# A change to a kernel

A Trainium2 kernel in raw Bass. Each change is traced through the code before it is run; then its result is given, and at the end why.

## The inputs

From the reference program:

~~~python
D_MODEL = 2048
BATCH = 1
SEQ = 512
DEPTH = 1
GMLP_CHUNK = 128
GMLP_GROUPS = 4
GMLP_GROUP_DIM = 128
GMLP_WIDTH = GMLP_GROUPS * GMLP_GROUP_DIM
DN_HEADS = 8
DN_HEAD_DIM = 128
DN_WIDTH = DN_HEADS * DN_HEAD_DIM
DN_CONV = 4
DN_CHUNK = 64
XA_HEADS = 4
XA_HEAD_DIM = 128
XA_WIDTH = XA_HEADS * XA_HEAD_DIM
N_MEM = 256
MIX_WIDTH = GMLP_WIDTH + DN_WIDTH + XA_WIDTH
EPS = 1e-6
SEG_WIDTHS = (GMLP_WIDTH, GMLP_WIDTH, GMLP_WIDTH,
              DN_WIDTH, DN_WIDTH, DN_WIDTH, DN_WIDTH, DN_HEADS, DN_HEADS,
              XA_WIDTH, XA_WIDTH)
IN_WIDTH = sum(SEG_WIDTHS)
SPLIT_POINTS = tuple(sum(SEG_WIDTHS[:i + 1]) for i in range(len(SEG_WIDTHS) - 1))
CHUNK = 64
Q_BLOCK = 128
HEAD_DIM = 128
D_MIX = D_MODEL
D_SB = D_MIX // 2
D_CH = D_MIX - D_SB
N_HEADS_SB = D_SB // HEAD_DIM
N_HEADS_CH = D_CH // HEAD_DIM
LEFT_CHUNKS = 8
BAND = LEFT_CHUNKS + 1
REL_CLIP = 256
N_REL = REL_CLIP + CHUNK
D_IN = 4 * D_SB + 4 * D_CH
NORM_EPS = 1e-6
NEG_BIG = -1e30
def setup_inputs(seed=0):
    out = dict(first_inputs(seed))
    for name, value in second_inputs(seed + 1).items():
        if name != "x":
            out[name + "_2"] = value
    return out
def setup_inputs(seed=0):
    import zlib
    import numpy as np
    out = dict(_drawn_inputs(seed))
    spreads = {}
    factors = {'gmlp_ln_g': 4.169,
     'gmlp_ln_b': 3.996,
     'gmlp_bs': 3.055,
     'mem_norm_g': 8.0,
     'norm_g_2': 6.546,
     'q_norm_g_2': 8.0,
     'k_norm_g_2': 8.0,
     'rel_bias_2': 8.0}
    for name, (base, spread) in spreads.items():
        noise = np.random.default_rng([zlib.crc32(name.encode()), seed]).standard_normal(out[name].shape)
        drawn = base * np.exp(spread * noise) if base else spread * noise
        out[name] = __import__('jax').numpy.asarray(drawn.astype(out[name].dtype))
    for name, factor in factors.items():
        out[name] = (out[name] * factor).astype(out[name].dtype)
    return out
~~~

## The kernel

This version passes the check below. Parts that the changes do not touch are left out, as marked.

~~~python
from contextlib import ExitStack
import numpy as np
import concourse.bass as bass
from concourse import mybir
P = 128
S = 512
D = 2048
KT = D // P
NB = S // P
EPS = 1e-6
SCALE = float(P) ** -0.5
NEG = -1e30
GM, DN, XA, MEM = 4, 8, 4, 256
# ... lines 14 to 19 left out
U_DN = U_X + 2 * XA
U_ZU = U_DN + 4 * DN
U_O1 = U_ZU + 2 * GM
U_D2 = U_O1 + KT
U_O2 = U_D2 + 8 * DN
U_END = U_O2 + KT
# ... lines 26 to 33 left out
C_LN, C_MEM, C_FIN, C_LN2 = 0, KT, 2 * KT, 3 * KT
# ... lines 35 to 39 left out
C_ALL = C_EVEN + LEVELS
# ... lines 41 to 47 left out
        self.eng, self.sem, self.base, self.n = eng, sem, 0, 0
# ... lines 49 to 58 left out
def build(nc, w, w_ab, xT, memT, rows_in, consts, negatives, params, ws_t, bs_b, ln_rows, rel, x1_dram, rows_dram, outT):
    with ExitStack() as ctx:
# ... lines 61 to 65 left out
        raw = [sb(f"raw{i}", [P, KT * P]) for i in range(2)]
        w_hi = [sb(f"w_hi{i}", [P, KT * P], F32R) for i in range(2)]
        w_lo = [sb(f"w_lo{i}", [P, KT * P], F32R) for i in range(2)]
# ... lines 69 to 78 left out
        par = sb("par", [P, C_ALL])
# ... lines 80 to 86 left out
        pb = [ctx.enter_context(nc.psum_tensor(f"pb{i}", [P, S], F32)) for i in range(6)]
# ... lines 88 to 90 left out
        Y, E, SS, SQ = tl(0), tl(1), tl(2), tl(3)
# ... lines 92 to 108 left out
        LB, SPB, WB = (scratch[:, i * S:i * S + NB * (NB + 1) // 2 * P] for i in (9, 12, 15))
# ... lines 110 to 117 left out
        MEMRAW, XR = tl(4, 8), tl(15)
# ... lines 119 to 136 left out
        AB = 2 * DN
        def pair(a, two):
            return a.rearrange("p (r two t) -> p r two t", two=2, t=P)[:, :, two, :]
        def turned(a):
            return pair(a, 1)[:, :, ::-1]
# ... lines 142 to 148 left out
        def bits(base, k):
            return par[:, base + k:base + k + 1]
# ... lines 151 to 155 left out
        def v3(a):
            return a.rearrange("p (c t) -> p c t", t=P)
        UP = [0, 512, 896, 1152]
        UN = [S - P * b for b in range(NB)]
# ... lines 160 to 169 stand in the diff
            dn_y dn_sig dn_s dn_sq dn_sl dn_ss dn_r dn_n
            rows_t rows_out rows_in eg kb dec_in dec_e kk at ai tp kbg m_lvl y_ps yt u_ps u_sb w_ps xy
            ks_ps vd vn_ps vn o_ps s_ps st o_sq o_sl o_ss o_r qg
# ... lines 173 to 179 stand in the diff
        @block.sync
        def _(sp):
            def load(u, slot):
                sp.dma_start(raw[slot][:, :], w[u]).then_inc(sem[f"w_in{slot}"], 16)
            def piece(u, f, n=1):
                c = slice(f * S, (f + n) * S)
                return sp.dma_start(raw[u][:, c], w[u][:, c])
            def mem(k, n, done):
                m = slice(k * MEM, (k + n) * MEM)
                sp.dma_start(MEMRAW[:, m], memT[:, m]).then_inc(sem[done], 16)
            piece(0, 0).then_inc(sem["early_in0"], 16)
            mem(0, 2, "par_in")
            mem(2, 2, "mem_in1")
            for f in (1, 2, 3):
                piece(0, f).then_inc(sem[f"early_in{f}"], 16)
            piece(1, 0).then_inc(sem["next_in"], 16)
            mem(4, 4, "mem_in2")
            piece(1, 1, 3).then_inc(sem["w_in1"], 16)
            mem(8, 4, "mem_in3")
            for u in (2, 3):
                sp.wait_ge(sem["hi"], 4 * (u - 1))
                sp.wait_ge(sem["lo"], 4 * (u - 1))
                load(u, u % 2)
                if u == 2:
                    mem(12, 4, "mem_in4")
            with sp.Fori(1, U_END // 2 - 1) as i:
                for slot in range(2):
                    sp.wait_ge(sem["hi"], 8 * i + 4 * slot + 4)
                    sp.wait_ge(sem["lo"], 8 * i + 4 * slot + 4)
                    load(2 * i + 2 + slot, slot)
            sp.wait_ge(sem["evac"], U_O2 + KT)
            sp.dma_start(outT[KT - 1], blk(OUTS, NB, NB)).then_inc(sem["par_in"], 16)
            sp.wait_ge(sem["par_in"], 48)
        @block.gpsimd
        def _(pool):
            def rows(h):
                for j, row in enumerate((GROW, BROW)):
# ... lines 217 to 221 left out
            def x_rows(i):
                if i >= 2:
                    pool.wait_ge(sem["row_sq"], i - 1)
# ... lines 225 to 229 left out
            pool.dma_start(WAB, w_ab).then_inc(sem["wab_in"], 16)
# ... lines 231 to 249 left out
            for j in range(2):
                for q in range(NB):
                    t = slice(q * 32, (q + 1) * 32)
# ... lines 253 to 256 left out
            def head(h, last=False):
                pool.wait_ge(sem["at"], h + 1)
                for k in range(LEVELS):
                    if k >= 2:
                        pool.wait_ge(sem["xy"], LEVELS * h + k - 1)
                    nc.gpsimd.tensor_tensor(v3(blk(ML, NB * (k % 2), 2)), pair(AT, 0),
                                            C[f"level{k}"].rearrange("p (c t) -> p c t", c=1).broadcast_to([P, 2, P]),
# ... lines 264 to 270 left out
            with pool.Fori(0, DN - 1) as h:
# ... lines 272 to 277 left out
            with pool.Fori(0, KT // 2 - 1) as i:
# ... lines 279 to 286 left out
            pool.dma_start(BIAS, rel[0]).then_inc(sem["b_bias"], 16)
            with pool.Fori(1, DN) as h:
                pool.wait_ge(sem["b_add"], NB * h)
                pool.dma_start(BIAS, rel[h]).then_inc(sem["b_bias"], 16)
# ... lines 291 to 298 stand in the diff
            pool.wait_ge(sem["evac"], U_O2 + KT - 1)
            pool.dma_start(outT[KT - 2], blk(OUTS, 0, NB)).then_inc(sem["o2_st0"], 16)
            for s in range(2):
                pool.wait_ge(sem[f"o2_st{s}"], 8 * KT - 16 * s)
        @block.scalar
        def _(act):
            st = Steps(act, sem["act_steps"])
            A = nc.scalar.activation
            def hi(u, slot, mid=None):
                act.wait_ge(sem[f"w_in{slot}"], 8 * u + 8 * slot)
                act.wait_ge(sem["unit"], u - 1)
                for q in range(4):
                    c = slice(q * S, (q + 1) * S)
                    A(w_hi[slot][:, c], raw[slot][:, c], ACT.Copy).then_inc(sem["hi"], 1)
                    if mid and q == 0:
                        mid()
            def sigmoid(ready, n, done):
                act.wait_ge(sem[ready], n)
                st.then(A(E, SS, ACT.Exp, scale=-1.0))
                st.then(A(E, E, ACT.Ln, bias=1.0))
                A(E, E, ACT.Exp, scale=-1.0).then_inc(sem[done], 1)
# ... lines 320 to 322 left out
            def rsqrt(dst, src, scale, ready, n, done):
                act.wait_ge(sem[ready], n)
                st.then(A(dst, src, ACT.Ln, bias=eps[:, 0:1], scale=scale))
                A(dst, dst, ACT.Exp, scale=-0.5).then_inc(sem[done], 1)
            def operand_hi(k, n=S):
                t = bass.ds(k * n, n) if not isinstance(k, int) else slice(k * n, (k + 1) * n)
                A(act_hi[:, t], big[:, t], ACT.Copy).then_inc(sem["act_hi"], 1)
            act.preload_act_table_set("natural_log_exp_and_others")
            act.dma_start(par[:, :], params).then_inc(sem["par_in"], 16)
            act.wait_ge(sem["init"], 1)
            def piece(u, f):
                c = slice(f * S, (f + 1) * S)
                A(w_hi[u][:, c], raw[u][:, c], ACT.Copy).then_inc(sem["hi"], 1)
            def mem_hi(k0, n, done, at=16):
                act.wait_ge(sem[done], at)
                for k in range(k0, k0 + n):
                    A(memory(k)[:, 0:MEM], MEMRAW[:, k * MEM:(k + 1) * MEM], ACT.Copy,
                      scale=par[:, C_MEM + k:C_MEM + k + 1]).then_inc(sem["act_hi"], 1)
# ... lines 341 to 343 left out
            mem_hi(2, 2, "mem_in1")
# ... lines 345 to 347 left out
            act.wait_ge(sem["next_in"], 16)
            piece(1, 0)
            mem_hi(4, 4, "mem_in2")
# ... lines 351 to 353 left out
            hi(2, 0, lambda: mem_hi(8, 4, "mem_in3"))
            def row_squares(i):
                t = ROW_ORDER[i]
                act.wait_ge(sem[f"slot_in{i % 2}"], 16 * (i // 2) + 16)
                A(ROWS[i % 2], ROWS[i % 2], ACT.Square, accum_out=RCOL[:, t:t + 1]).then_inc(sem["row_sq"], 1)
            def row_scales(t0, t1, n):
                act.wait_ge(sem["row_sq"], n)
                r = RCOL[:, t0:t1]
                st.then(A(r, r, ACT.Ln, bias=eps[:, 0:1], scale=1.0 / D))
                st.then(A(r, r, ACT.Exp, scale=-0.5))
                for t in range(t0, t1):
                    ins = A(blk(DIAG, t), C["ident"], ACT.Copy, scale=RCOL[:, t:t + 1])
                ins.then_inc(sem["diag"], 1)
            def x_hi(i0, i1):
                for i in range(i0, i1):
# ... lines 369 to 371 left out
                    A(act_hi[:, k * S:(k + 1) * S], big[:, k * S:(k + 1) * S], ACT.Copy,
                      scale=par[:, C_LN + k:C_LN + k + 1]).then_inc(sem["act_hi"], 1)
            hi(3, 1, lambda: mem_hi(12, 4, "mem_in4"))
            hi(4, 0)
            x_hi(0, 2)
            hi(5, 1)
            x_hi(2, 4)
            hi(6, 0)
            row_squares(0)
            hi(7, 1)
            x_hi(4, 6)
            hi(U_V, 0)
            row_squares(1)
            x_hi(6, 8)
            hi(U_V + 1, 1)
# ... lines 387 to 391 left out
            hi(U_V + 2, 0)
            x_hi(12, KT)
            act.wait_ge(sem["x_ps"], 1)
            A(XR, pb[1][:, :], ACT.Copy).then_inc(sem["x_r"], 1)
            act.wait_ge(sem["consts_in"], 64)
            A(sums[:, :], SUMS_IN, ACT.Copy)
            for i in range(XT, MT + XT):
# ... lines 399 to 405 stand in the diff
            A(gate["beta"][:, :], gate["beta"][:, :], ACT.Exp, scale=-1.0).then_inc(sem["ab_act"], 1)
            hi(U_X, U_X % 2)
            act.wait_ge(sem["ab_gc"], 1)
            A(gate["egl"][:, :], gate["a"][:, :], ACT.Exp)
            A(gate["ekd"][:, :], gate["t"][:, :], ACT.Exp).then_inc(sem["ab_e"], 1)
            def gelu(u, n):
# ... lines 412 to 414 left out
                st.then(A(E, SQ, ACT.Exp, scale=-GELU_SLOPE))
                st.then(A(E, E, ACT.Ln, bias=1.0))
                A(E, E, ACT.Exp, scale=-1.0).then_inc(sem["ge_sig"], 1)
            def v_in(c):
# ... lines 419 to 422 left out
                A(blk(GV, NB * c, NB), chunk_bank[c][:, :], ACT.Copy, scale=RCOL[:, MT + c:MT + c + 1]).then_inc(sem["evac"], 1)
# ... lines 424 to 426 left out
            def v_sig(c):
                e = blk(VTOK, NB * c, NB)
                act.wait_ge(sem["ge_t"], c + 1)
                st.then(A(e, e, ACT.Exp, scale=-GELU_SLOPE))
                st.then(A(e, e, ACT.Ln, bias=1.0))
                A(e, e, ACT.Exp, scale=-1.0).then_inc(sem["ge_sig"], 1)
            def v_var(c):
# ... lines 434 to 436 left out
                st.then(A(r, r, ACT.Ln, bias=eps[:, 0:1], scale=1.0 / (GM * P)))
                A(r, r, ACT.Exp, scale=-0.5).then_inc(sem["ln_r"], 1)
# ... lines 439 to 445 left out
            hi(U_X + 1, (U_X + 1) % 2)
# ... lines 447 to 449 left out
            with act.Fori(0, XA) as i:
                st.enter(i, 2)
                hi(2 * i + U_X + 2, U_X % 2)
                for b in range(2):
                    act.wait_ge(sem["x_max"], 2 * i + b + 1)
                    for c in (2 * b, 2 * b + 1):
                        m = slice((c % 2) * MEM, (c % 2 + 1) * MEM)
# ... lines 457 to 460 left out
                A(v3(MVH), head_values(i), ACT.Copy).then_inc(sem["x_pt"], 1)
                for b in range(2):
                    act.wait_ge(sem["x_tp"], 2 * i + b + 1)
                    A(XPH[:, b * S:(b + 1) * S], pb[2 + b][:, :], ACT.Copy).then_inc(sem["x_pt"], 1)
# ... lines 465 to 474 left out
            def level(h, k):
# ... lines 476 to 479 left out
                if k < LEVELS - 1:
                    A(UI[:, 0:P], pb[2][:, 0:P], ACT.Copy).then_inc(sem["u_sb"], 1)
                else:
                    A(UI[:, 0:P], pb[2][:, 0:P], ACT.Copy, scale=bits(C_ODD, k))
                    A(UI[:, P:2 * P], pb[2][:, 0:P], ACT.Copy, scale=bits(C_EVEN, k)).then_inc(sem["u_sb"], 1)
            def new_value(h, c):
                act.wait_ge(sem["vn_ps"], NB * h + c + 1)
                A(VN, pb[1][:, 0:P], ACT.Copy).then_inc(sem["vn"], 1)
# ... lines 488 to 575 left out
            A(E, E, ACT.Exp, scale=-1.0).then_inc(sem["ge_sig"], 1)
# ... lines 577 to 579 left out
            def o1_squares(k):
# ... lines 581 to 586 left out
                A(SS, x1, ACT.Square, scale=par[:, at(k + C_FIN)]).then_inc(sem["o1_sq"], 1)
# ... lines 588 to 593 left out
            def x1_hi(k):
                t = slice(k * S, (k + 1) * S)
                A(act_hi[:, t], big[:, t], ACT.Copy, scale=g2[:, k:k + 1]).then_inc(sem["act_hi"], 1)
# ... lines 597 to 609 left out
            def d2_head(h, last=False):
# ... lines 611 to 613 left out
                for j in range(3):
                    next_hi(j)
                    if j < 2:
                        act.wait_ge(sem["evac"], u + (j + 1))
                        A([QH, KH][j], [QA, KA][j], ACT.Copy).then_inc(sem["a_hi"], 1)
                for i, c in enumerate(reversed(range(NB))):
# ... lines 620 to 622 left out
                    st.then(A(lb, lb, ACT.Exp, scale=-1.0))
# ... lines 624 to 630 left out
                for b in range(NB):
                    act.wait_ge(sem["a_tp"], NB * h + b + 1)
                    A(WBH[:, UP[b]:UP[b] + UN[b]], pb[b][:, 0:UN[b]], ACT.Copy).then_inc(sem["a_wh"], 1)
                for j in range(2):
# ... lines 635 to 640 left out
                    A([QH, KH][j], [QB, KBN][j], ACT.Copy).then_inc(sem["b_hi"], 1)
# ... lines 642 to 647 left out
                A(VTH, pb[4][:, :], ACT.Copy).then_inc(sem["b_vh"], 1)
# ... lines 649 to 652 left out
                for b in range(NB):
                    act.wait_ge(sem["b_tp"], NB * h + b + 1)
                    A(PTH[:, UP[b]:UP[b] + UN[b]], pb[b][:, 0:UN[b]], ACT.Copy).then_inc(sem["b_pt"], 1)
# ... lines 656 to 662 left out
                if last:
                    act.wait_ge(sem["unit"], U_O2)
# ... lines 665 to 667 left out
            with act.Fori(0, DN - 1) as h:
# ... lines 669 to 671 left out
            d2_head(DN - 1, True)
            act.wait_ge(sem["mixed"], M1 + 2 * DN)
            operand_hi(KT - 1)
            with act.Fori(0, KT // 2 - 1) as i:
# ... lines 676 to 681 stand in the diff
            V = nc.vector
            def lo(u, slot, quarters=range(4)):
                for q in quarters:
                    dve.wait_ge(sem["hi"], 4 * u + (q + 1))
                    c = slice(q * S, (q + 1) * S)
                    V.tensor_tensor(w_lo[slot][:, c], raw[slot][:, c], w_hi[slot][:, c].bitcast(F32), ALU.subtract)\
                        .then_inc(sem["lo"], 1)
            def unit(u):
                dve.wait_ge(sem["unit"], u + 1)
            def operand_lo(k, before):
                t = bass.ds(k * S, S) if not isinstance(k, int) else slice(k * S, (k + 1) * S)
                dve.wait_ge(sem["act_hi"], k + (before + 1))
                V.tensor_tensor(act_lo[:, t], big[:, t], act_hi[:, t].bitcast(F32), ALU.subtract).then_inc(sem["act_lo"], 1)
            def chunks(mask):
                return mask.rearrange("p (c t) -> p c t", c=1).broadcast_to([P, NB, P])
            V.memset(eps[:, :], EPS).then_inc(sem["init"], 1)
            V.memset(WARM, 0.0).then_inc(sem["init"], 1)
            for u in range(4):
                lo(u, u % 2, (0,))
                for k in range(4 * u, 4 * u + 4):
                    dve.wait_ge(sem["act_hi"], k + 1)
                    V.scalar_tensor_tensor(memory(k)[:, MEM:S], MEMRAW[:, k * MEM:(k + 1) * MEM],
                                           par[:, C_MEM + k:C_MEM + k + 1], memory(k)[:, 0:MEM].bitcast(F32),
                                           ALU.mult, ALU.subtract).then_inc(sem["act_lo"], 1)
                lo(u, u % 2, (1, 2, 3))
            V.tensor_tensor(g2[:, :], par[:, C_FIN:C_FIN + KT], par[:, C_LN2:C_LN2 + KT], ALU.mult)
            def x_low(i):
                k = X_ORDER[i]
                t = slice(k * S, (k + 1) * S)
                dve.wait_ge(sem["act_hi"], KT + i + 1)
                V.scalar_tensor_tensor(act_lo[:, t], big[:, t], par[:, C_LN + k:C_LN + k + 1], act_hi[:, t].bitcast(F32),
                                       ALU.mult, ALU.subtract).then_inc(sem["act_lo"], 1)
            def mem_out(quad):
                for f in range(4):
                    if f < 3:
                        dve.wait_ge(sem["m_ps"], 3 * quad + f + 1)
# ... lines 718 to 721 left out
                    V.tensor_reduce(dst, mem_bank[4 * quad + f][:, :].rearrange("p (h m) -> p m h", m=MEM), AX, ALU.add)\
                        .then_inc(sem["evac"], 1)
            lo(4, 0)
# ... lines 725 to 731 stand in the diff
            lo(6, 0)
            x_low(2)
            x_low(3)
            lo(7, 1)
            x_low(4)
            x_low(5)
            lo(U_V, 0)
            mem_out(1)
            lo(U_V + 1, 1)
            for i in range(6, 12):
                x_low(i)
            lo(U_V + 2, 0)
            for i in range(12, KT):
                x_low(i)
# ... lines 746 to 752 stand in the diff
            bias8 = par[:, C_DT:C_DT + DN].rearrange("p (c h) -> p c h", c=1).broadcast_to([P, NB, DN])
            both = Y[:, 0:NB * 2 * DN].rearrange("p (c f) -> p c f", f=AB)
            st.then(V.tensor_reduce(both, pb[0][:, :].rearrange("p (c x f) -> p c f x", c=NB, f=32)[:, :, 0:AB, :], AX, ALU.add))
# ... lines 756 to 762 stand in the diff
            a8 = small[:, 0:DN].rearrange("p (c h) -> p c h", c=1).broadcast_to([P, NB, DN])
            V.scalar_tensor_tensor(gv["g"], gv["a"], -1.0, a8, ALU.mult, ALU.mult).then_inc(sem["ab_g"], 1)
            dve.wait_ge(sem["ab_act"], 3)
            st.then(V.tensor_scalar(gate["beta"][:, :], gate["beta"][:, :], 1.0, None, ALU.add))
            st.then(V.reciprocal(gate["beta"][:, :], gate["beta"][:, :]))
            dve.wait_ge(sem["ab_cum"], 1)
            n = NB * DN
            V.tensor_copy(gate["gc"][:, :], pb[0][:, 0:n])
            st.then(V.tensor_copy(gate["a"][:, :], pb[0][:, n:2 * n]))
            V.tensor_tensor(gate["t"][:, :], gate["a"][:, :], gate["gc"][:, :], ALU.subtract).then_inc(sem["ab_gc"], 1)
            dve.wait_ge(sem["ab_e"], 1)
            for j, name in enumerate(("gc", "beta")):
                V.transpose(gate_rows[:, j * 32:(j + 1) * 32], gate[name][:, :]).then_inc(sem["rows_t"], 1)
            def gelu(u, slot, n, dst, mid=None):
                unit(u)
                V.tensor_tensor(Y, bank[slot][:, :], XR, ALU.mult).then_inc(sem["evac"], 1)
                dve.wait_ge(sem["ge_sq"], n)
                st.then(V.tensor_scalar(SQ, SQ, GELU_CUBE, 1.0, ALU.mult, ALU.add))
# ... lines 781 to 786 left out
            def silu(u, slot, ready, done, n, dst):
                unit(u)
                V.tensor_tensor(dst, bank[slot][:, :], XR, ALU.mult).then_inc(sem["evac"], 1)
                dve.wait_ge(sem["evac"], u + 1)
                V.tensor_scalar(SS, dst, SILU_FLOOR, None, ALU.max).then_inc(sem[ready], 1)
                dve.wait_ge(sem[done], n)
                st.then(V.tensor_tensor(dst, dst, E, ALU.mult))
            def v_poly(c):
                y, t = blk(GV, NB * c, NB), blk(VTOK, NB * c, NB)
                dve.wait_ge(sem["ge_sq"], c + 1)
                st.then(V.tensor_scalar(t, t, GELU_CUBE, 1.0, ALU.mult, ALU.add))
                st.then(V.tensor_tensor(t, t, y, ALU.mult))
                V.tensor_scalar(t, t, SILU_FLOOR / GELU_SLOPE, None, ALU.max).then_inc(sem["ge_t"], 1)
            def v_mean(c):
# ... lines 801 to 803 left out
                st.then(V.tensor_reduce(mean, y, AX, ALU.add))
                V.tensor_scalar(mean, mean, -1.0 / (GM * P), None, ALU.mult).then_inc(sem["ln_s"], 1)
            def v_norm(c):
                y = blk(GV, NB * c, NB)
                dve.wait_ge(sem["ln_r"], c + 1)
                st.then(V.scalar_tensor_tensor(y, y, stat[:, c:c + 1], LNG, ALU.add, ALU.mult))
                V.scalar_tensor_tensor(blk(VTOK, NB * c, NB), y, stat[:, NB + c:NB + c + 1], LNB, ALU.mult, ALU.add)\
                    .then_inc(sem["ln_v"], 1)
            dve.wait_ge(sem["x_ps"], 3)
            V.tensor_tensor(MK.rearrange("p (h m) -> p h m", m=MEM), MK.rearrange("p (h m) -> p h m", m=MEM),
                            bank[0][:, 0:MEM].rearrange("p (h m) -> p h m", h=1).broadcast_to([P, XA, MEM]), ALU.mult)
# ... lines 815 to 818 left out
            lo(U_X, U_X % 2)
# ... lines 820 to 827 left out
            with dve.Fori(0, XA) as i:
# ... lines 829 to 831 left out
                V.scalar_tensor_tensor(CQ, bank[U_X % 2][:, :], SCALE, XR, ALU.mult, ALU.mult).then_inc(sem["evac"], 1)
# ... lines 833 to 861 left out
            def conv(h, j, tensor):
                u0 = U_DN + j
# ... lines 864 to 867 left out
                V.tensor_tensor(SS, bank[u0 % 2][:, :], XR, ALU.mult).then_inc(sem["evac"], 1)
# ... lines 869 to 874 left out
                V.tensor_scalar(SS, Y, SILU_FLOOR, None, ALU.max).then_inc(sem["dn_y"], 1)
            def q_or_k(h, j, p=None, mid=None):
# ... lines 877 to 881 left out
                V.tensor_tensor(SS, Y, E, ALU.mult).then_inc(sem["dn_s"], 1)
# ... lines 883 to 895 left out
                scale = SCALE if j == 0 else 1.0
# ... lines 897 to 899 left out
            def z_of_head(h, p=None):
                u0 = U_DN + 2
# ... lines 902 to 904 left out
                V.tensor_tensor(Y, bank[u0 % 2][:, :], XR, ALU.mult).then_inc(sem["evac"], 1)
                dve.wait_ge(sem["evac"], u + 1)
                V.tensor_scalar(SS, Y, SILU_FLOOR, None, ALU.max).then_inc(sem["dn_y"], 1)
# ... lines 908 to 921 left out
                V.tensor_tensor(pair(AT, 0), pair(AT, 0), pair(AT, 1), ALU.add).then_inc(sem["at"], 1)
# ... lines 923 to 930 left out
            def v_of_head(h, p=None):
# ... lines 932 to 936 left out
                V.tensor_tensor(pair(VT, 1), turned(Y), turned(E), ALU.mult).then_inc(sem["dn_n"], 1)
# ... lines 938 to 945 left out
            def z_unit(g, between=None):
                u0 = U_ZU
                u = 2 * g + u0
                unit(u)
                V.tensor_tensor(GZ, bank[u0 % 2][:, :], XR, ALU.mult).then_inc(sem["evac"], 1)
                dve.wait_ge(sem["evac"], u + 1)
                V.tensor_scalar(SS, GZ, SILU_FLOOR, None, ALU.max).then_inc(sem["z_y"], 1)
# ... lines 953 to 958 left out
            def u_unit(g, mid=None):
                u0 = U_ZU + 1
# ... lines 961 to 987 left out
            def level(h, k):
# ... lines 989 to 1001 left out
                if k < LEVELS - 1:
                    V.tensor_tensor(packed(XIE, k + 1), blocks(k + 1, 1, 0), blocks(k + 1, 0, 1), ALU.add).then_inc(sem["xy"], 1)
# ... lines 1004 to 1011 left out
            def recurrence(h, lo_part, keys=None):
                for c in range(NB):
# ... lines 1014 to 1025 left out
                    else:
                        V.scalar_tensor_tensor(ST, ST, gate["egl"][:, bass.ds(h + DN * c, 1)], pb[3][:, 0:P],
                                               ALU.mult, ALU.add).then_inc(sem["st"], 1)
# ... lines 1029 to 1032 left out
            def head_out(h):
# ... lines 1034 to 1037 left out
                V.tensor_tensor(pair(out, 1), turned(OSQ), pair(SZ, 1), ALU.mult).then_inc(sem["mixed"], 1)
# ... lines 1039 to 1084 left out
            def x1_tile(i, j):
                u0 = U_O1 + j
# ... lines 1087 to 1090 left out
                V.tensor_tensor(x1, bank[u0 % 2][:, :], blk(XIN, NB * j, NB), ALU.add).then_inc(sem["evac"], 1)
            def x1_sums(n):
# ... lines 1093 to 1095 left out
                V.tensor_tensor(ACC2, ACC2, SS, ALU.add).then_inc(sem["o1_acc"], 1)
# ... lines 1097 to 1124 left out
            def d2_head(h, last=False):
                u = 8 * h + U_D2
                def slot(j):
# ... lines 1128 to 1130 left out
                def gate_in(j, dst):
                    unit(u + j)
                    V.tensor_tensor(dst, bank[slot(j)][:, :], R12, ALU.mult).then_inc(sem["evac"], 1)
                    dve.wait_ge(sem["evac"], u + (j + 1))
                    V.tensor_scalar(SS, dst, SILU_FLOOR, None, ALU.max).then_inc(sem["g_y"], 1)
# ... lines 1136 to 1149 left out
                for i, c in enumerate(reversed(range(NB))):
# ... lines 1151 to 1155 left out
                    sp = SPB[:, t][:, ::-1]
                    st.then(V.tensor_tensor_scan(LB[:, t][:, ::-1], sp, sp, 0.0, ALU.add, ALU.max))
                    st.then(V.tensor_tensor(WB[:, t], pb[c][:, 0:DNN[c]], LB[:, t], ALU.subtract))
                    V.scalar_tensor_tensor(WB[:, own], WB[:, own], 0.0, C["hide"], ALU.min, ALU.add).then_inc(sem["a_x"], 1)
# ... lines 1160 to 1166 left out
                for j in range(2):
                    unit(u + 4 + j)
                    V.tensor_tensor(Y, bank[slot(4 + j)][:, :], R12, ALU.mult).then_inc(sem["evac"], 1)
# ... lines 1170 to 1182 left out
                    else:
                        V.scalar_tensor_tensor(KBN, Y, par[:, C_KG:C_KG + 1], E, ALU.mult, ALU.mult).then_inc(sem["b_n"], 1)
# ... lines 1185 to 1189 left out
                for c in range(NB):
                    pc = PB[:, DO[c]:DO[c] + DNN[c]]
                    dve.wait_ge(sem["b_sc"], NB * h + c + 1)
                    V.tensor_tensor(pc, pb[c][:, 0:DNN[c]], BIAS[:, S - DNN[c]:S], ALU.add).then_inc(sem["b_add"], 1)
# ... lines 1194 to 1196 left out
                V.tensor_tensor(VBT, bank[slot(6)][:, :], R12, ALU.mult).then_inc(sem["evac"], 1)
# ... lines 1198 to 1208 left out
                for b in range(NB):
                    t = slice(UP[b], UP[b] + UN[b])
# ... lines 1211 to 1225 left out
                if last:
                    for k in range(12, KT - 1):
                        operand_lo(k, 4 * KT)
                    lo(U_O2 + 1, (U_O2 + 1) % 2, (0, 1))
                    operand_lo(KT - 1, 4 * KT)
                    lo(U_O2 + 1, (U_O2 + 1) % 2, (2, 3))
                else:
                    next_lo(7)
            with dve.Fori(0, DN - 1) as h:
                st.enter(h, 1 + 4 * NB + 1 + 1 + NB + 2 + 2)
# ... lines 1236 to 1246 stand in the diff
                    .then_inc(sem["o2_xf"], 1)
                dve.wait_ge(sem["o2_xf"], n)
                unit(2 * i + u0)
                V.tensor_tensor(blk(OUTS, NB * j, NB), bank[u0 % 2][:, :], X2, ALU.add)\
                    .then_inc(sem["evac"], 1)
            for j in range(2):
                out_tile(0, j)
            with dve.Fori(1, KT // 2 - 1) as i:
                for j in range(2):
                    dve.wait_ge(sem[f"o2_st{j}"], 16 * i)
# ... lines 1257 to 1263 stand in the diff
                return nc.tensor.matmul(out, a, b, start=start, stop=stop, skip_group_check=skip)
            def tp(out, a):
                return nc.tensor.transpose(out, a, C["ident"])
            def mm3(out, a, b, i, cols):
                mm(out, blk(a[0], i), b[0][:, cols], True, False)
                mm(out, blk(a[0], i), b[1][:, cols], False, False)
                return mm(out, blk(a[1], i), b[0][:, cols], False, True)
            def gemm(u, slot, k0=0, k1=KT, before=None, free=False):
                out = bank[slot][:, :]
                if k0 == 0:
                    pe.wait_ge(sem["evac"], u - 1)
                for k in range(k0, k1):
                    if k % 4 == 0:
                        pe.wait_ge(sem["hi"], 4 * u + (k // 4 + 1))
                        pe.wait_ge(sem["lo"], 4 * u + (k // 4 + 1))
                    if before is not None:
                        pe.wait_ge(sem["act_hi"], before + k + 1)
                        pe.wait_ge(sem["act_lo"], before + k + 1)
                    ah, al = act_hi[:, k * S:(k + 1) * S], act_lo[:, k * S:(k + 1) * S]
                    wh, wl = w_hi[slot][:, k * P:(k + 1) * P], w_lo[slot][:, k * P:(k + 1) * P]
                    mm(out, wh, ah, k == 0, False)
                    mm(out, wh, al, False, False)
                    ins = mm(out, wl, ah, False, k == KT - 1)
                    if free and k in (3, 7, 11):
                        ins.then_inc(sem["tiles"], 1)
                if k1 == KT:
                    ins.then_inc(sem["unit"], 1)
            def mem_block(u):
                quad, q = divmod(u, 4)
                slot = u % 2
                for f in range(4):
                    out = mem_bank[4 * quad + f]
                    pe.wait_ge(sem["hi"], 4 * u + f + 1)
                    pe.wait_ge(sem["lo"], 4 * u + f + 1)
                    for k in range(4 * q, 4 * q + 4):
# ... lines 1299 to 1301 left out
                        c = slice(f * S + (k - 4 * q) * P, f * S + (k - 4 * q + 1) * P)
                        mm(out[:, :], w_hi[slot][:, c], m[:, :], k == 0, False)
                        ins = mm(out[:, MEM:2 * MEM], w_lo[slot][:, c], m[:, 0:MEM], False, k == KT - 1)
                    if q == 3 and f < 3:
                        ins.then_inc(sem["m_ps"], 1)
                ins.then_inc(sem["unit"], 1)
            pe.wait_ge(sem["init"], 2)
# ... lines 1309 to 1312 left out
            def v_gemm(j, quarters, chunks=range(NB)):
                u = U_V + j
                slot = u % 2
                for q in quarters:
                    pe.wait_ge(sem["hi"], 4 * u + q + 1)
                    pe.wait_ge(sem["lo"], 4 * u + q + 1)
                    pe.wait_ge(sem["act_hi"], KT + 4 * j + q + 1)
                    pe.wait_ge(sem["act_lo"], KT + 4 * j + q + 1)
                    f = slice(q * S, (q + 1) * S)
                    for c in chunks:
                        t = slice(X_ORDER[4 * j + q] * S + c * P, X_ORDER[4 * j + q] * S + (c + 1) * P)
                        out = chunk_bank[c][:, :]
                        mm(out, act_hi[:, t], w_hi[slot][:, f], j == 0 and q == 0, False)
                        mm(out, act_hi[:, t], w_lo[slot][:, f], False, False)
# ... lines 1327 to 1333 stand in the diff
                    for j in range(4):
                        k = 4 * g + j
                        ins = mm(pb[0][32 * j:32 * j + AB, :], WAB[:, k * AB:(k + 1) * AB],
                                 big[:, k * S:(k + 1) * S], g == 0, g == KT // 4 - 1)
                ins.then_inc(sem["ab_mm"], 1)
# ... lines 1339 to 1346 left out
            pe.wait_ge(sem["diag"], 1)
            mm(pb[1][:, :], C["ones"], DIAG[:, MT * P:(MT + XT) * P]).then_inc(sem["x_ps"], 1)
            ab_gemm()
            v_gemm(2, [0, 1])
            pe.wait_ge(sem["x_r"], 1)
# ... lines 1352 to 1358 stand in the diff
            pe.wait_ge(sem["diag"], 2)
            mm(bank[0][:, 0:MEM], C["ones"], DIAG[:, 0:MT * P]).then_inc(sem["x_ps"], 1)
            v_gemm(2, [2, 3]).then_inc(sem["unit"], 1)
            pe.wait_ge(sem["ab_g"], 1)
            n = NB * DN
            for two, upto in ((0, C["tri_from"]), (1, C["tri_to"])):
                mm(pb[0][:, 0:n].rearrange("p (r two h) -> p r two h", two=2, h=DN)[:, :, two, :], upto,
                   gate["g"][:, :].rearrange("p (r two h) -> p r two h", two=2, h=DN)[:, :, two, :])
            mm(pb[0][:, n:2 * n], C["ones"], gate["g"][:, :]).then_inc(sem["ab_cum"], 1)
            for c in range(NB):
                ins = v_gemm(GM - 1, range(4), [c])
                ins.then_inc(sem["v_ps" if c < NB - 1 else "unit"], 1)
            pe.wait_ge(sem["sp_w"], 1)
            with pe.Fori(0, XA) as i:
                u = 2 * i + U_X
                z = (U_X + 1) % 2
                gemm(u, U_X % 2)
                gemm(u + 1, z, 0, 4)
# ... lines 1377 to 1381 left out
                gemm(u + 1, z, 4, 10)
# ... lines 1383 to 1387 left out
                gemm(u + 1, z, 10, KT)
                pe.wait_ge(sem["x_ptl"], 2 * i + 2)
                for b in range(2):
                    t = slice(b * S, (b + 1) * S)
# ... lines 1392 to 1399 left out
            def dn_gemm(h, j, k0, k1):
                gemm(4 * h + (U_DN + j), (U_DN + j) % 2, k0, k1)
# ... lines 1402 to 1540 left out
            def projection(u0, before, pairs, free):
                for j in range(2):
                    gemm(u0 + j, (u0 + j) % 2, before=before if j == 0 else None)
                with pe.Fori(1, pairs - 1) as i:
                    for j in range(2):
                        gemm(2 * i + (u0 + j), (u0 + j) % 2)
                for j in range(2):
                    u = u0 + 2 * pairs - 2 + j
                    gemm(u, u % 2, free=free and j == 1)
# ... lines 1550 to 1615 left out
                pe.wait_ge(sem["b_vtok"], h + 1)
                pe.wait_ge(sem["b_ptl"], NB * h + NB)
                values(PTH, PTL).then_inc(sem["b_o"], 1)
            with pe.Fori(0, DN - 1) as h:
# ... lines 1620 to 1626 stand in the diff
    odd = np.arange(P)[:, None] >> np.arange(LEVELS)[None, :] & 1
    return -odd.astype(np.float32), odd.astype(np.float32) - 1
def constants():
    j, i = np.meshgrid(np.arange(P), np.arange(P), indexing="ij")
# ... lines 1631 to 1635 left out
def kernel(**inputs):
# ... lines 1637 to 1656 left out
    assert w.shape[0] == U_END
# ... lines 1658 to 1660 left out
    params = np.concatenate([
        cols(f["ln_g"][0]), cols(f["mem_norm_g"][0]), cols(f["final_g"]), cols(f["norm_g_2"][0]),
        conv, cols(f["dn_norm_g"][0]), cols(f["q_norm_g_2"][0]),
        cols(f["k_norm_g_2"][0]), np.broadcast_to(f["dn_a_log"][0], (P, DN)), np.broadcast_to(f["dn_dt_bias"][0], (P, DN)), *row_bits()],
# ... lines 1665 to 1667 left out
    arrays = {
# ... lines 1669 to 1677 left out
        "bs_b": np.broadcast_to(f["gmlp_bs"][0].reshape(1, GM * P), (P, GM * P)),
        "ln_rows": np.broadcast_to(np.concatenate([f["gmlp_ln_g"][0], f["gmlp_ln_b"][0]])[None, :], (P, 2 * gm)),
# ... lines 1680 to 1690 left out
~~~

## The check

Each version is built for the chip and then run in the instruction-level simulator with its race detector on. The run must end, and the outputs must be finite and agree with the reference within bounds. A version can fail by a data race, a semaphore race, a deadlock, NaN or inf, wrong values, a read of memory that it has not written, or a refusal by the build. The simulator fills memory that was never written with NaN and refuses most reads of bytes that still belong to an earlier tile. The race detector takes semaphore waits and drains, with what follows from them, as order. Queue order serves between TensorE's matmuls and transposes, except in the row-tile case below; on another engine it does not order a compute instruction's write after an earlier compute instruction's read, whatever the distance. It also counts as data races, when nothing orders them, two engines on one PSUM bank and 32-partition quadrant, reads included; two matmuls from different row tiles of one tiling mode into one bank and quadrant; and two Pool instructions in which different Q7 cores both read or both write the same 16 partitions, the cores being counted from each operand's start partition. A wait on an engine's compute instruction covers its earlier compute instructions. Most reads of SBUF or PSUM bytes last written under another tensor's name are refused, padding included.

## Change 1, to the kernel above

~~~diff
--- before.py
+++ after.py
@@ -160,10 +160,10 @@
         DO = [0, 128, 384, 768]
         DNN = [P * (b + 1) for b in range(NB)]
         names = """consts_in cst_in par_in tile_in0 tile_in1 tile_in2 tile_in3 early_in0 early_in1 early_in2 early_in3 w_in0 w_in1 hi lo unit evac act_hi act_lo tiles
-            mem_in1 mem_in2 mem_in3 mem_in4 next_in m_ps wab_in wab ab_mm ab_sb row_sq diag x_ps x_r
+            mem_in1 mem_in2 mem_in3 mem_in4 next_in m_ps wab_in ab_dve ab_mm row_sq diag x_ps x_r
             mixed
             dve_steps act_steps
-            ab_ps ab_exp ab_act ab_g ab_cum ab_e ab_gc
+            ab_ps ab_act ab_g ab_cum ab_e ab_gc
             ge_sq ge_t ge_sig z_y z_sig
             v_ps ln_s ln_r ln_v sp_w sp_o gated
             x_sc x_max x_exp x_p x_tp x_pt x_ptl x_o xz_y xz_sig
@@ -173,7 +173,7 @@
             slot_in0 slot_in1 o1_sq o1_acc o1_st o1_ss o1_r1 o1_t o1_r2 o1_r12
             a_vps a_vtok a_hi a_lo a_z a_l a_x a_w a_tp a_wh a_wl a_o
             g_y g_sig b_sq b_sql b_hi b_lo b_ss b_r b_n b_vps b_vh b_vtok b_bias b_sc b_add b_max b_exp b_p b_tp b_pt b_ptl b_o
-            o2_x0 o2_x1 o2_xf o2_st0 o2_st1 init""".split()
+            o2_x0 o2_x1 o2_xf o2_st0 o2_st1 init rest0 rest1""".split()
         sem = {n: ctx.enter_context(nc.semaphore(n)) for n in names}
         gate_v = {n: t[:, :].rearrange("p (c h) -> p c h", h=DN) for n, t in gate.items()}
         block = ctx.enter_context(nc.Block())
@@ -291,8 +291,10 @@
             pool.wait_ge(sem["mixed"], M1 + 2 * DN)
             for s in range(2):
                 pool.dma_start(blk(XIN, NB * s, NB), x1_dram[s]).then_inc(sem[f"o2_x{s}"], 16)
-            with pool.Fori(0, KT // 2 - 1) as i:
+            for i in range(KT // 2 - 1):
                 for s in range(2):
+                    pool.wait_ge(sem["lo"], 4 * (2 * i + U_O2 + s + 3))
+                    pool.dma_start(w_lo[s][:, :], w[2 * i + (U_O2 + s + 2)], accum_op=ALU.add).then_inc(sem[f"rest{s}"], 16)
                     pool.wait_ge(sem["evac"], 2 * i + (U_O2 + s + 1))
                     pool.dma_start(outT[2 * i + s], blk(OUTS, NB * s, NB)).then_inc(sem[f"o2_st{s}"], 16)
                     pool.dma_start(blk(XIN, NB * s, NB), x1_dram[2 * i + s + 2]).then_inc(sem[f"o2_x{s}"], 16)
@@ -399,7 +401,7 @@
                 row_squares(i)
             row_scales(0, MT, MT + XT)
             hi(U_V + 3, 1)
-            act.wait_ge(sem["ab_exp"], 1)
+            act.wait_ge(sem["ab_dve"], 3)
             st.then(A(gate["t"][:, :], gate["t"][:, :], ACT.Exp, scale=-1.0))
             A(gate["t"][:, :], gate["t"][:, :], ACT.Ln, bias=1.0).then_inc(sem["ab_act"], 1)
             A(small[:, 0:DN], par[:, C_ALOG:C_ALOG + DN], ACT.Exp).then_inc(sem["ab_act"], 1)
@@ -676,6 +678,9 @@
                 for j in range(2):
                     u0 = U_O2 + j
                     hi(2 * i + u0 + 2, u0 % 2)
+                    for q in range(4):
+                        c = slice(q * S, (q + 1) * S)
+                        A(w_lo[j][:, c], raw[j][:, c], ACT.Copy, scale=-1.0).then_inc(sem["lo"], 1)
         @block.vector
         def _(dve):
             st = Steps(dve, sem["dve_steps"])
@@ -725,7 +730,7 @@
             mem_out(0)
             dve.wait_ge(sem["wab_in"], 16)
             ab = WAB.rearrange("p (k j) -> p k j", j=AB)
-            V.tensor_tensor(ab, ab, par[:, C_LN:C_LN + KT].rearrange("p (k j) -> p k j", j=1).broadcast_to([P, KT, AB]), ALU.mult)                .then_inc(sem["wab"], 1)
+            V.tensor_tensor(ab, ab, par[:, C_LN:C_LN + KT].rearrange("p (k j) -> p k j", j=1).broadcast_to([P, KT, AB]), ALU.mult)                .then_inc(sem["ab_dve"], 1)
             lo(5, 1)
             x_low(0)
             x_low(1)
@@ -746,7 +751,7 @@
             dve.wait_ge(sem["ab_mm"], 1)
             dve.wait_ge(sem["x_r"], 1)
             V.tensor_tensor(pair(SS, 0), pair(pb[0][:, :], 0), pair(XR, 0), ALU.mult)
-            V.tensor_tensor(pair(SS, 1), turned(pb[0][:, :]), turned(XR), ALU.mult).then_inc(sem["ab_sb"], 1)
+            V.tensor_tensor(pair(SS, 1), turned(pb[0][:, :]), turned(XR), ALU.mult).then_inc(sem["ab_dve"], 1)
             lo(U_V + 3, 1)
             dve.wait_ge(sem["ab_ps"], 1)
             gv = gate_v
@@ -756,7 +761,7 @@
             V.tensor_scalar(gv["beta"], both[:, :, DN:2 * DN], SILU_FLOOR, None, ALU.max)
             st.then(V.tensor_tensor(gv["a"], both[:, :, 0:DN], bias8, ALU.add))
             st.then(V.tensor_scalar(gv["g"], gv["a"], -1.0, None, ALU.mult))
-            V.tensor_tensor(gv["t"], gv["a"], gv["g"], ALU.max).then_inc(sem["ab_exp"], 1)
+            V.tensor_tensor(gv["t"], gv["a"], gv["g"], ALU.max).then_inc(sem["ab_dve"], 1)
             dve.wait_ge(sem["ab_act"], 1)
             st.then(V.scalar_tensor_tensor(gate["a"][:, :], gate["a"][:, :], 0.0, gate["t"][:, :], ALU.max, ALU.add))
             dve.wait_ge(sem["ab_act"], 2)
@@ -1236,11 +1241,9 @@
                 d2_head(h)
                 st.leave(DN - 1)
             d2_head(DN - 1, True)
-            def out_tile(i, j, more=True):
+            def out_tile(i, j):
                 u0 = U_O2 + j
                 n = 2 * i + j + 1
-                if more:
-                    lo(2 * i + u0 + 2, u0 % 2)
                 dve.wait_ge(sem[f"o2_x{j}"], 16 * i + 16)
                 dve.wait_ge(sem["evac"], 2 * i + u0)
                 V.scalar_tensor_tensor(X2, blk(XIN, NB * j, NB), par[:, bass.ds(2 * i + j + C_FIN, 1)], R1, ALU.mult, ALU.mult)\
@@ -1257,7 +1260,7 @@
                     out_tile(i, j)
             for j in range(2):
                 dve.wait_ge(sem[f"o2_st{j}"], 16 * (KT // 2 - 1))
-                out_tile(KT // 2 - 1, j, False)
+                out_tile(KT // 2 - 1, j)
         @block.tensor
         def _(pe):
             def mm(out, a, b, start=True, stop=True, skip=False):
@@ -1327,7 +1330,7 @@
                         ins = mm(out, act_lo[:, t], w_hi[slot][:, f], False, j == GM - 1 and q == 3)
                 return ins
             def ab_gemm():
-                pe.wait_ge(sem["wab"], 1)
+                pe.wait_ge(sem["ab_dve"], 1)
                 pe.wait_ge(sem["evac"], 6)
                 for g in range(KT // 4):
                     pe.wait_ge(sem[f"tile_in{g}"], 16)
@@ -1352,7 +1355,7 @@
             for n in range(XA):
                 ins = tp(pb[1][:, n * P:(n + 1) * P], MVF[:, n * MEM + P:(n + 1) * MEM])
             ins.then_inc(sem["x_ps"], 1)
-            pe.wait_ge(sem["ab_sb"], 1)
+            pe.wait_ge(sem["ab_dve"], 2)
             for c in range(NB):
                 ins = tp(pb[0][:, c * P:(c + 1) * P], blk(SS, c))
             ins.then_inc(sem["ab_ps"], 1)
@@ -1620,7 +1623,12 @@
                 d2_head(h)
                 gemm(8 * h + (U_D2 + 8), U_D2 % 2)
             d2_head(DN - 1)
-            projection(U_O2, 4 * KT, KT // 2, False)
+            for j in range(2):
+                gemm(U_O2 + j, j, before=4 * KT if j == 0 else None)
+            with pe.Fori(1, KT // 2) as i:
+                for j in range(2):
+                    pe.wait_ge(sem[f"rest{j}"], 16 * i)
+                    gemm(2 * i + (U_O2 + j), j)
 def negatives():
     return np.concatenate([-np.tril(np.ones((P, P), np.float32)), -np.ones((P, P), np.float32)], axis=1)
 def row_bits():
~~~

### Trace

1. Inventory, in diff order.
   - Names: `wab`, `ab_sb`, `ab_exp` become `ab_dve`; `rest0`, `rest1` are added. Net count is zero.
   - Pool tail: the loop is unrolled in Python. Each (i, s) gains a wait on `lo` and an accumulating DMA from `w` into `w_lo[s]`, with `rest{s}` += 16.
   - ACT: `ab_exp` >= 1 becomes `ab_dve` >= 3.
   - ACT tail: after each `hi`, four copies of `raw[j]` times -1 into `w_lo[j]`, each `lo` += 1.
   - DVE: three increments go to `ab_dve`; `out_tile` loses its `lo(...)` call and the `more` flag.
   - PE: waits `ab_dve` >= 1 and >= 2. The last projection is written out, with a wait on `rest{j}` >= 16*i.

2. Unit numbers. `hi(7, 1)` is followed by `hi(U_V, 0)`, so U_V is 8; `hi(U_V + 3, 1)` and then `hi(U_X, ...)` give U_X = 12. Then U_DN = 12+8 = 20, U_ZU = 52, U_O1 = 60, U_D2 = 76, U_O2 = 76+64 = 140, U_END = 156. U_O2 is even, so `gemm(U_O2 + j, j)` picks the same slot as `u % 2`. The PE loop gives 140, 141, then i=1: 142, 143, up to i=7: 154, 155. That is 16 units, with `before=4 * KT` kept on unit 140.

3. `ab_dve`. All three increments are on DVE: the WAB multiply (1), the second `SS` product (2), the `gv["t"]` max (3). The second follows `dve.wait_ge(sem["ab_mm"], 1)`, and `ab_mm` comes after PE's wait for 1. The third follows `ab_ps`, which PE raises after its wait for 2. Each wait has one increment that can meet it, and ACT's value 3 has the meaning of the old `ab_exp` 1. This closes.

4. Is the new arithmetic right? ACT writes -raw into the F32R tile, which rounds as `w_hi` does, giving -w_hi. Adding `w[u]` leaves w - w_hi, the value that DVE's `ALU.subtract` gave. Rounding is symmetric in sign, so the magnitudes match. The DMA source is DRAM and the destination SBUF, on Pool. The Trainium skill's DMA page gives both accumulate and cast to SWDGE, so the engine is allowed. It does not say how the builder treats an accumulate into a float32r tile; that remains a small uncertainty. Each destination element is named once.

5. Does the accumulate wait for its base? For i=0, s=0 Pool waits `lo` >= 4*143 = 572, the end of unit 142, and fetches `w[142]`. For s=1: 576, `w[143]`. For i=3, s=0: 4*149 = 596, `w[148]`. For i=6, s=1: 4*156 = 624, `w[155]`. PE waits for `rest0` >= 16 before unit 142, and for `rest1` >= 112 before unit 155. Each `rest` semaphore has one DMA in flight: the next in the same slot needs ACT's next base, which needs the unit that consumed the previous one. The full 16 is awaited, as the page requires.

6. Could the waits form a cycle? Pool at (0,0) issues the accumulate for 142 before its wait for evac of unit 140. ACT's base for 142 needs `unit` >= 141, meaning unit 140 finished. Unit 140 waits for nothing in the new chain. At (0,1), base 143 needs unit 141 finished, then the accumulate is issued. Of the two `rest` semaphores, PE's 142 needs only `rest0`. DVE's output tile 2 needs `o2_st0` and `o2_x0`, issued at (0,0) after evac >= 141. No cycle; at the end, i=6 s=1 prepares unit 155 and the stores run as before.

7. Is the old content of `w_lo[0]` safe when ACT overwrites it for 142? `hi(142, 0)` contains `act.wait_ge(sem["unit"], u - 1)`, value 141, which PE raises after unit 140's last matmul. `w_in0` is awaited at 8*142 = 1136 = 71*16, the 71 loads of units 2, 4, ..., 142. The raw tile is new. The write closes on the `unit` wait.

8. Who increments `lo` now? Until unit 141 it is DVE; from 142 on it is ACT. Is there a wait that orders the changeover? DVE's last part is
   `operand_lo(KT - 1, 4 * KT)` then `lo(U_O2 + 1, (U_O2 + 1) % 2, (2, 3))`.
   These last two increments are meant to carry `lo` from 566 to 567 and 568. ACT's first new increment is meant to be 569.

9. ACT's path after `operand_hi(KT - 1)` is directly `with act.Fori(0, KT // 2 - 1) as i:`, then `hi(142, 0)`. Its waits are `w_in0` >= 1136 and `unit` >= 141.
   - `w_in0`: SP's load of 142 is at i=70, slot 0, with `lo` >= 8*70+4 = 564. That is the end of unit 140 and does not cover 567 or 568.
   - `unit` 141: unit 140 needs `lo` >= 564 and `act_lo` >= 80. The latter covers `operand_lo(15)`, which precedes the two subtractions. It does not cover them.
   ACT's `hi` copies wait for no `lo` value. The new copies have no wait of their own.

10. Could another engine supply the order? Unit 141's own end would cover 568, but ACT asks for it only in `hi(143, 1)`, with `unit` >= 142. This comes after the four `lo` increments of unit 142. Pool and DVE evacuation are not on ACT's path there. Nothing printed between `operand_hi(KT - 1)` and the new copies supplies the edge; the left-out lines of `d2_head` precede `operand_hi(15)`, on which DVE's `operand_lo(15)` and hence its tail depend. They cannot wait for that tail without a cycle.

11. Consequence by count. Suppose DVE has finished `operand_lo(15)` but is late with quarters 2 and 3: `lo` = 566. ACT's first two negated copies can make it 568. PE in `gemm(141, 1)` waits `lo` >= 567 at k=8 and >= 568 at k=12; ACT's increments can meet both before `w_lo[1]` is filled. SP's load of 143 into `raw[1]` waits `lo` >= 8*70+8 = 568; it can also be let through while DVE still reads `raw[1]`. In the old code all `lo` increments were on one engine, so this could not arise.

12. Does usual timing hide it? ACT must first make four `hi` copies of 512 elements, and DVE has only two subtractions left, so the values are probably right in a run. That is timing, not a semaphore edge. The same waits can be met by different increments, a fault of order whatever the duration.

13. The remaining changeovers. After 568, only ACT increments `lo`, in queue order. SP's load of 144 waits `lo` >= 572, Pool waits for 572 and 576; these inherit the mixed count, but once DVE is finished they are sound. `w_lo[1]` is overwritten for 143 only after unit 141, through `unit` >= 142.

14. Weighing. The accumulate itself, its counts, slots and lack of a cycle hold. The fault is the unordered handover of `lo` from DVE to ACT around 566 to 569. The resulting overlap on `w_lo[1]` or `raw[1]` is possible only if the wrong increments meet the wait, while the ambiguity of the count exists on every schedule. The forecast is a semaphore race on `lo`, with a builder refusal of the float32r accumulate as the lesser risk.

Verdict before the run: it fails with a semaphore race (chance of passing: 13 in 100).

### Result

The version failed with a semaphore race.

~~~text
SemaphoreRace: Activation (I-1630) increments semaphore 114:lo from 568 to 569 and is not ordered after SP (I-7957)'s wait for it >= 568, which can be met by DVE (I-3744) (incremented it to 567), DVE (I-3746) (incremented it to 568) and also by DVE (I-3744) (incremented it to 567) and this update: on hardware the wait may pass after either.
~~~

## Trying a fix

Steps 8 to 11 found this fault: I-1630 is Activation's first new `lo` increment, 568 to 569, I-3744 and I-3746 are DVE's last two, and I-7957 is SP's wait at 568. Activation must wait for `lo` 568 before its tail loop, which also covers PE's waits.

~~~diff
--- before.py
+++ after.py
@@ -675,4 +675,5 @@
             act.wait_ge(sem["mixed"], M1 + 2 * DN)
             operand_hi(KT - 1)
+            act.wait_ge(sem["lo"], 4 * (U_O2 + 2))
             with act.Fori(0, KT // 2 - 1) as i:
                 for j in range(2):
~~~

Only DVE can bring `lo` to 568 before the new wait, so every Activation increment follows the increments that the SP and PE waits count. DVE's tail needs `hi` 568 and `act_hi` 80, likely both raised before the wait, so no cycle arises. Later increments share one engine. The remaining risk is a hidden second fault, chiefly wrong values or rounding from the accumulate into the float32r tile; that is less likely than a pass. Chance of passing: 77 in 100.

The patched version passed the check.

The pass confirms the added `lo` wait and that the accumulate builds and gives values within bounds; it was not run on a chip. The patch cures the fault and keeps all of change 1. It gives up an overlap: the `hi(142, 0)` copies now also wait for DVE's tail, though only the negated copies need to. A wait between the two would do. The forecast's likely `hi` 568 rests on left-out lines of `d2_head`.

## Why change 1 failed

The rule comes from the check's message: a wait that different increments can meet is a race. An increment outside a wait's count is safe when it is ordered after that wait, or after the increments that the wait counted. Before change 1 every increment of `lo` stood on DVE, so queue order supplied the second.

A chip has no protecting edge either. By the code, SP could overwrite `raw[1]` while DVE reads it, and PE could read the last two quarters of `w_lo[1]` too early. Likely rare, since ACT makes four `hi` copies first; not run.

The trace in hindsight. The forecast was right. Steps 8 to 11 decided it, and they hold. The message confirms SP's wait; it does not name PE's waits for 567 and 568, which rest on the code.

Step 4's doubt about accumulating into a float32r tile is settled for the build and simulator, because the patched version keeps that DMA. The accumulate order in step 5 and the absence of a cycle in step 6 survive there too, on `lo` itself. Step 12's estimate of usual timing is a guess.

To carry over. When a change moves the later increments of a counting semaphore to another engine, check, for each wait on the old counts, that the new engine's first increment is ordered after that wait or after the increments that it counts; otherwise add a wait for the old engine's last count, or give the new engine its own semaphore.
